# A change to a kernel

A Trainium2 kernel in Tile. Each change is traced through the code before it is run; then its result is given, and at the end why.

## The inputs

From the reference program:

~~~python
D_MODEL = 2048
BATCH = 1
SEQ = 1024
DEPTH = 1
GRID_W = 64
PLE_DIM = 256
D_ATTN = 1024
N_HEADS = 8
N_KV_HEADS = 2
HEAD_DIM = D_ATTN // N_HEADS
ROPE_THETA = 10000.0
Q_BLOCK = 128
D_SSM = 1024
SSM_GROUP = 16
N_SSM_GROUPS = D_SSM // SSM_GROUP
SSM_STATE = 64
DT_MIN = 0.001
DT_MAX = 0.1
D_MIX = D_ATTN + D_SSM
D_KV = N_KV_HEADS * HEAD_DIM
IN_SPLITS = (D_ATTN, D_KV, D_KV, D_ATTN, D_SSM, D_SSM)
D_IN = sum(IN_SPLITS)
EPS = 1e-6
kernel_name = "hybrid_gqa_axialrope_bis5_block"
~~~

The reference program's inputs, by name, type and shape:

~~~text
x: float32 [1, 1024, 2048]
p: float32 [1, 1, 1024, 256]
norm_mix: float32 [1, 2048]
w_in: float32 [1, 2048, 4608]
q_norm: float32 [1, 128]
k_norm: float32 [1, 128]
ssm_a_re: float32 [1, 2, 64, 64]
ssm_a_im: float32 [1, 2, 64, 64]
ssm_log_dt: float32 [1, 2, 64]
ssm_b_re: float32 [1, 2, 64, 64, 16]
ssm_b_im: float32 [1, 2, 64, 64, 16]
ssm_c_re: float32 [1, 2, 64, 16, 64]
ssm_c_im: float32 [1, 2, 64, 16, 64]
ssm_d: float32 [1, 1024]
w_glu: float32 [1, 1024, 2048]
b_glu: float32 [1, 2048]
w_out: float32 [1, 2048, 2048]
norm_ple: float32 [1, 2048]
w_ple_gate: float32 [1, 2048, 2048]
w_ple_proj: float32 [1, 256, 2048]
norm_final: float32 [2048]
~~~

## The kernel

This version passes the check below. Parts that the changes do not touch are left out, as marked.

~~~python
import math
from contextlib import ExitStack
import concourse.bass as bass
import concourse.tile as tile
from concourse import mybir
from concourse.masks import make_identity
from concourse._compat import with_exitstack
F32 = mybir.dt.float32
F32R = mybir.dt.float32r
I32 = mybir.dt.int32
ALU = mybir.AluOpType
AF = mybir.ActivationFunctionType
AX = mybir.AxisListType
SEQ = 1024
DM = 2048
KD = 16
HD = 128
NH = 8
NKV = 2
REP = NH // NKV
NG = 64
T = 8
C = 128
EPS = 1e-6
MAGIC = 12582912.0
# ... lines 26 to 30 left out
NPRM = 57
P_ER, P_EI, P_WR, P_WI, P_WN, P_RC, P_RS, P_CR, P_CI, P_RHO = 0, 8, 16, 24, 32, 40, 47, 54, 55, 56
class Lazy:
    def __init__(self, make):
        self.make, self.t = make, None
    def get(self):
        if self.t is None:
            self.t = self.make()
        return self.t
    def __getitem__(self, idx):
        return Lazy(lambda: self.get()[idx])
def ssm_params(nc, pool, are, aim, ldt, sgn, prm):
    ops = []
    def g(a):
        return a.get() if isinstance(a, Lazy) else a
    def new(dt=F32):
        return Lazy(lambda: pool.tile([128, NG], dt, name="sp", tag="sp", bufs=28))
    def pair():
        return Lazy(lambda: pool.tile([128, 2, NG], F32, name="sq", tag="sq", bufs=10))
    def tt(a, b, op, out=None, eng=nc.vector):
        out = new() if out is None else out
        ops.append(lambda: eng.tensor_tensor(g(out), g(a), g(b), op))
        return out
    def mul(a, b, out=None):
        return tt(a, b, ALU.mult, out)
    def ts(a, s1, op0, s2=None, op1=None, out=None):
        out = new() if out is None else out
        if s2 is None:
            ops.append(lambda: nc.vector.tensor_scalar(g(out), g(a), s1, None, op0))
        else:
            ops.append(lambda: nc.vector.tensor_scalar(g(out), g(a), s1, s2, op0, op1))
        return out
    def stt(a, s, b, op0, op1, out=None):
        out = new() if out is None else out
        ops.append(lambda: nc.vector.scalar_tensor_tensor(g(out), g(a), s, g(b), op0, op1))
        return out
    def rnd(a):
        return ts(ts(a, MAGIC, ALU.add), -MAGIC, ALU.add)
    def horner(x, coefs):
        acc = ts(x, coefs[-1], ALU.mult)
        for c in coefs[-2::-1]:
            acc = stt(acc, c, x, ALU.add, ALU.mult)
        return acc
    def pow2(n):
        t = ts(n, 127.0, ALU.add, 8388608.0, ALU.mult)
        i = new(I32)
        ops.append(lambda: nc.vector.tensor_copy(g(i), g(t)))
        return Lazy(lambda: g(i).bitcast(F32))
    def exp_parts(x):
        n = rnd(ts(x, 1.0 / math.log(2.0), ALU.mult))
        r = stt(n, -LN2_HI, x, ALU.mult, ALU.add)
        r = stt(n, -LN2_LO, r, ALU.mult, ALU.add)
        p = horner(r, [1.0 / math.factorial(k) for k in range(1, 9)])
        n1 = ts(n, -126.0, ALU.max, 127.0, ALU.min)
        n2 = ts(tt(n, n1, ALU.subtract), -126.0, ALU.max, 127.0, ALU.min)
        return p, pow2(n1), pow2(n2)
    def both(a):
        return Lazy(lambda: g(a)[:, None, :].to_broadcast((128, 2, NG)))
    def cmul(a, b, eng=nc.vector):
        t1 = tt(a, both(b[:, 0]), ALU.mult, pair(), eng)
        t2 = tt(a, both(b[:, 1]), ALU.mult, pair(), eng)
        out = pair()
        tt(t1[:, 0], t2[:, 1], ALU.subtract, out[:, 0], eng)
        tt(t1[:, 1], t2[:, 0], ALU.add, out[:, 1], eng)
        return out
    def col(j):
        return prm[:, :, j]
    def cols(part, j, step):
        return prm[part, :, j : j + step + 1 : step].rearrange("p g r -> p r g")
    def copy(out, a, eng=nc.vector):
        ops.append(lambda: eng.tensor_copy(g(out), g(a)))
    x = ts(ldt, -250.0, ALU.max, 150.0, ALU.min)
    p, f1, f2 = exp_parts(x)
# ... lines 104 to 114 left out
    r = stt(k, -PI3, r, ALU.mult, ALU.add)
    half = ts(k, 0.5, ALU.mult)
    d = tt(half, rnd(half), ALU.subtract)
    sg1 = stt(d, -8.0, d, ALU.mult, ALU.mult)
    sg = ts(sg1, 1.0, ALU.add)
# ... lines 120 to 124 left out
    cm1 = tt(mul(cm, sg), sg1, ALU.add)
    cs = ts(cm1, 1.0, ALU.add, out=u[:, 0])
    ph = u
    for _ in range(3):
# ... lines 129 to 134 left out
    ts(ph[:, 1], -1.0, ALU.mult, out=conj[:, 1])
    pl = nc.gpsimd
    for j in range(7):
        copy(cols(slice(0, 128), P_RC + j, P_RS - P_RC), rot, pl)
        if j < 6:
            rot = cmul(rot, rot, pl)
    lam = pair()
    l1 = tt(mul(em1, cs), cm1, ALU.add)
    li = mul(rho, sn, lam[:, 1])
    mul(rho, cs, lam[:, 0])
    den = tt(mul(lre, lre), mul(aim, aim), ALU.add)
    rden = new()
    ops.append(lambda: nc.vector.reciprocal(g(rden), g(den)))
    mul(tt(mul(l1, lre), mul(li, aim), ALU.add), rden, col(P_CR))
    mul(tt(mul(li, lre), mul(l1, aim), ALU.subtract), rden, col(P_CI))
# ... lines 150 to 152 left out
    e0 = pair()
    ops.append(lambda: nc.vector.memset(g(e0[:, 0]), 1.0))
    ops.append(lambda: nc.vector.memset(g(e0[:, 1]), 0.0))
    e = e0
    fw, bw = slice(0, 64), slice(64, 128)
    for n in range(T + 1):
        if n < T:
# ... lines 160 to 166 left out
        if n < T:
            e = cmul(e, lam) if n else lam
    return ops
class Kernel:
    NBIG = 33
    BUFS = {
        "W": 2, "tab": 1, "E": 1, "WT": 1, "r1": 1, "r2": 1, "vr": 1, "z": 1,
        "tz": 2, "tq": 2, "zz": 1, "t4": 1,
    }
    XRAW = ("tz", "tq", "zz", "t4")
    CYCLE = ("W", "W", "tab", "E", "WT", "r1", "r2", "vr", "z")
    W_DMA, W_SPLIT = 4, 2
    SSM_PERIOD = 13
    def __init__(self, ctx, tc, ins, out):
        self.tc, self.nc, self.ctx = tc, tc.nc, ctx
        self.i, self.out = ins, out
        def pool(name, **kw):
            return ctx.enter_context(tc.tile_pool(name=name, **kw))
# ... lines 185 to 187 left out
        self.sm = pool("sm", bufs=1)
# ... lines 189 to 192 left out
    def bg(self, gen):
        self.bgs.append(gen)
    def tick(self):
        for g in list(self.bgs):
            try:
                next(g)
            except StopIteration:
                self.bgs.remove(g)
    def drain(self):
        while self.bgs:
            self.tick()
    def b4(self, name, shape=(128, SEQ), dt=F32):
        return self.big.tile(list(shape), dt, name=name, tag="big")
    def t2k(self, tag, shape=(128, 512), dt=F32):
        pool = self.sm if tag in self.XRAW else self.sp
        return pool.tile(list(shape), dt, name=tag, tag=tag, bufs=self.BUFS[tag])
    def cyc(self, tags=CYCLE):
        self.ncyc += 1
        return self.t2k(tags[(self.ncyc - 1) % len(tags)])
    def psA(self, name):
        return self.ps.tile([128, SEQ], F32, name=name, tag="A", bufs=2)
    def psC(self, name, shape=(128, 512)):
        return self.ps.tile(list(shape), F32, name=name, tag="C", bufs=4)
    @staticmethod
    def half(h):
        return slice(512 * h, 512 * h + 512)
    def split(self, H, L, src, scale=None):
        nc = self.nc
        if scale is None:
            nc.scalar.copy(H, src)
            nc.vector.tensor_tensor(L, src, H.bitcast(F32), ALU.subtract)
        else:
            nc.scalar.activation(H, src, AF.Copy, scale=scale)
            nc.vector.scalar_tensor_tensor(L, src, scale, H.bitcast(F32), ALU.mult, ALU.subtract)
    def split_pool(self, H, L, src):
        nc = self.nc
        nc.gpsimd.tensor_copy(H, src)
        nc.gpsimd.tensor_tensor(L, src, H.bitcast(F32), ALU.subtract)
    def rsqrt(self, ss, n, out):
        nc = self.nc
        m = ss.shape[-1]
        w = self.t2k("tq", (128, 3, NH * T))
        v, r, t = w[:, 0, :m], w[:, 1, :m], w[:, 2, :m]
        nc.vector.tensor_scalar(v, ss, 1.0 / n, EPS, ALU.mult, ALU.add)
        nc.scalar.activation(r, v, AF.Sqrt)
        nc.vector.reciprocal(r, r)
        nc.vector.tensor_tensor(t, r, r, ALU.mult)
        nc.vector.tensor_tensor(t, t, v, ALU.mult)
        nc.vector.tensor_scalar(t, t, -0.5, 1.5, ALU.mult, ALU.add)
        nc.vector.tensor_tensor(out, r, t, ALU.mult)
    def colsum(self, sqs, more=None):
        pc = self.psC("cs")
        for i, sq in enumerate(sqs):
            for b in range(4):
                c, s = 4 * i + b, slice(128 * b, 128 * b + 128)
                self.nc.tensor.matmul(
                    pc[:, c : c + 1], sq[:, s], self.ones[:, 0:1], start=True, stop=more is None
                )
                if more is not None:
                    self.nc.tensor.matmul(pc[:, c : c + 1], more[i][:, s], self.ones[:, 0:1], start=False, stop=True)
        return pc[:, 0 : 4 * len(sqs)]
    def spread(self, cols):
        dg = self.t2k("tq", (128, 4, 128))
        for b in range(4):
            self.nc.vector.tensor_scalar(dg[:, b], self.ident, cols[:, b : b + 1], None, ALU.mult)
        return dg.rearrange("p b c -> p (b c)")
    def rows(self, dg):
        pc = self.psC("bc")
        self.nc.tensor.matmul(pc, self.ones, dg, start=True, stop=True)
        return pc
    def w_plan(self):
        q = []
        def tile_(w, nk):
            q.extend((w[:, 128 * j : 128 * min(j + 4, nk)], min(4, nk - j)) for j in range(0, nk, 4))
        w_in = self.i["w_in"]
        first = self.order[:2]
        for j in range(4):
            for kind, n in first:
                q.append((w_in[self.COL[kind] + n, :, self.half(j)], 4))
        for kind, n in self.order[2:]:
            tile_(w_in[self.COL[kind] + n], KD)
        for _ in range(2):
            for n in range(8):
# ... lines 276 to 285 left out
    def w_dma(self):
        src, k = self.wq[len(self.w_raw)]
        raw = self.wp.tile([128, 512], F32, name="wraw", tag="wraw", bufs=3)
        self.nc.sync.dma_start(raw[:, : k * 128], src)
        self.w_raw.append(raw)
    def w_split(self):
        n = len(self.w_hl)
        k = self.wq[n][1]
        H = self.wp.tile([128, 4, 128], F32R, name="wH", tag="wH", bufs=4)
        L = self.wp.tile([128, 4, 128], F32R, name="wL", tag="wL", bufs=4)
        self.split(H[:, :k], L[:, :k], self.w_raw[n].rearrange("p (k m) -> p k m", m=128)[:, :k])
        self.w_raw[n] = None
        self.w_hl.append((H, L))
    def w_next(self):
        n = self.wi
        while len(self.w_raw) < min(n + self.W_DMA + 1, len(self.wq)):
            while len(self.w_hl) < len(self.w_raw) - 2:
                self.w_split()
            self.w_dma()
        while len(self.w_hl) < min(n + self.W_SPLIT + 1, len(self.wq)):
            self.w_split()
        self.wi += 1
        r = self.w_hl[n]
        self.w_hl[n] = None
        return r
    def consts(self):
        nc, c = self.nc, self.const
        self.vec = c.tile([128, 80], F32, name="vec")
        nc.sync.dma_start(self.vec, self.i["vec"])
        self.g_mix = self.vec[:, 0:16]
        self.g_ple = self.vec[:, 16:32]
        self.g_fin = self.vec[:, 32:48]
        self.b_glu = self.vec[:, 48:64]
        self.g_q = self.vec[:, 64:65]
        self.g_k = self.vec[:, 65:66]
        self.ident = c.tile([128, 128], F32, name="ident")
        make_identity(nc, self.ident)
        self.ones = c.tile([128, 128], F32, name="ones")
        nc.gpsimd.memset(self.ones, 1.0)
        self.mask = c.tile([128, C], F32, name="mask")
        nc.gpsimd.memset(self.mask, 1.0)
        nc.gpsimd.memset(self.mask[0:64, 0:1], 0.0)
        nc.gpsimd.memset(self.mask[64:128, C - 1 : C], 0.0)
        self.dT = c.tile([64, NG], F32, name="dT")
        self.rope_t = c.tile([128, 2, 64], F32, name="rope_t")
        self.Bm = []
        for j in range(2):
            t = c.tile([128, 2, 2, 48], F32, name=f"Bm{j}")
            nc.gpsimd.memset(t, 0.0)
            self.Bm.append(t)
        self.rq = c.tile([128, NH * T], F32, name="rq")
        self.rqs = c.tile([128, NH * T], F32, name="rqs")
        self.rk = c.tile([128, T], F32, name="rk")
        self.xsq = c.tile([128, SEQ], F32, name="xsq")
    def scratch(self):
        def d(name, shape=(128, SEQ)):
            return self.dr.tile(list(shape), F32, name=name)
        self.d_u = [d(f"d_u{n}", (T, 128, C)) for n in range(8)]
        self.d_y = [d(f"d_y{n}", (T, 128, C)) for n in range(8)]
        self.d_ga = [d(f"d_ga{n}") for n in range(8)]
        self.d_gs = [d(f"d_gs{n}") for n in range(8)]
        self.d_q = [d(f"d_q{n}") for n in range(NH)]
        self.d_k = [d(f"d_k{n}") for n in range(NKV)]
        self.d_v = [d(f"d_v{n}") for n in range(NKV)]
        self.d_o = [d(f"d_o{n}") for n in range(NH)]
        self.d_h = [[d(f"d_h{f}_{n}", (128, 512)) for n in range(KD)] for f in range(2)]
        self.d_prm = d("d_prm", (128, NG, NPRM))
    def x_dma(self, k):
        if k >= KD:
            return
        for h in range(2):
            xt = self.xp.tile([128, 512], F32, name="xraw", tag="xraw", bufs=10)
            self.nc.sync.dma_start(xt, self.i["xT"][k][:, self.half(h)])
            self.xraw.append(xt)
    def x_split(self, k):
        nc = self.nc
        H = self.b4(f"hH{k}", dt=F32R)
        L = self.b4(f"hL{k}", dt=F32R)
        self.hH.append(H)
        self.hL.append(L)
        for h in range(2):
            s = self.half(h)
            xt = self.xraw.pop(0)
            self.split(H[:, s], L[:, s], xt, self.g_mix[:, k : k + 1])
            if k == 0:
                nc.scalar.activation(self.xsq[:, s], xt, AF.Square)
            else:
                sq = self.xp.tile([128, 512], F32, name="xq", tag="xq", bufs=4)
                eng = nc.vector if h else nc.gpsimd
                if h:
                    nc.scalar.activation(sq, xt, AF.Square)
                else:
                    nc.gpsimd.tensor_tensor(sq, xt, xt, ALU.mult)
                eng.tensor_tensor(self.xsq[:, s], self.xsq[:, s], sq, ALU.add)
    def x_rstd(self):
        self.rstd = self.xsq
        pc = self.colsum([self.xsq[:, self.half(h)] for h in range(2)])
        yield
        self.rsqrt(pc, DM, self.rk)
        dg = [self.spread(self.rk[:, 4 * h : 4 * h + 4]) for h in range(2)]
        for _ in range(4):
            yield
        for h in range(2):
            r = self.rows(dg[h])
            self.nc.vector.tensor_copy(self.xsq[:, self.half(h)], r)
        yield
    def mm_k(self, ps, w, kk, k):
        nc = self.nc
        H, L = w
        rH, rL = self.hH[k], self.hL[k]
        for h in range(2):
            s = self.half(h)
            nc.tensor.matmul(ps[h], H[:, kk, :], rH[:, s], start=(k == 0), stop=False)
            nc.tensor.matmul(ps[h], H[:, kk, :], rL[:, s], start=False, stop=False)
        for h in range(2):
            nc.tensor.matmul(ps[h], L[:, kk, :], rH[:, self.half(h)], start=False, stop=(k == KD - 1))
    def psA2(self, name):
        t = self.psA(name)
        return [t[:, 0:512], t[:, 512:1024]]
    def inproj(self, kind, n, ps=None):
        ps = self.psA2(f"z{kind}{n}") if ps is None else ps
        for k in range(KD):
            if k % 4 == 0:
                w = self.w_next()
            self.mm_k(ps, w, k % 4, k)
            self.tick()
        self.bg(getattr(self, "fin_" + kind)(n, ps))
    def evac(self, ps, h):
        z = self.t2k("tz")
        self.nc.vector.tensor_tensor(z, ps[h], self.rstd[:, self.half(h)], ALU.mult)
        return z, self.half(h)
    def fin_u(self, j, ps):
        for h in range(2):
            z, s = self.evac(ps, h)
            yield
            self.nc.sync.dma_start(
                self.d_u[j][4 * h : 4 * h + 4].rearrange("t f c -> f t c"), z.rearrange("p (t c) -> p t c", t=4)
            )
    def fin_gate(self, dst, ps):
        for h in range(2):
            z, s = self.evac(ps, h)
            self.nc.scalar.activation(z, z, AF.Silu)
            yield
            yield
            self.nc.sync.dma_start(dst[:, s], z)
    def fin_ga(self, j, ps):
        return self.fin_gate(self.d_ga[j], ps)
    def fin_gs(self, j, ps):
        return self.fin_gate(self.d_gs[j], ps)
    def fin_v(self, j, ps):
        nc = self.nc
        zs = [self.evac(ps, h) for h in range(2)]
        for _ in range(4):
            yield
        os_ = []
        for z, s in zs:
            pc = self.psC("vtr")
            for b in range(4):
                nc.tensor.transpose(pc[:, 128 * b : 128 * b + 128], z[:, 128 * b : 128 * b + 128], self.ident)
            o = self.t2k("tq")
            nc.scalar.copy(o, pc)
            os_.append((o, s))
            yield
        for o, s in os_:
            yield
            nc.sync.dma_start(self.d_v[j][:, s], o)
    def rope_ap(self, which, p, h):
        n = p.stop - p.start
        if p.start < 64:
            return self.rope_t[p, which, 0:16][:, None, :, None].to_broadcast((n, 4, 16, 8))
        a = self.rope_t[p, which, 32 * h : 32 * h + 32].rearrange("p (t j) -> p t j", t=4)
        return a[:, :, None, :].to_broadcast((n, 4, 16, 8))
    def rope(self, z, g, dst):
        nc = self.nc
        def v4(a):
            return a.rearrange("p (t b j) -> p t b j", t=4, j=8)
        nc.vector.tensor_scalar(z, z, g, None, ALU.mult)
        yield
        yield
        t2 = self.t2k("t4", (128, SEQ))
        for a in range(4):
            b = a ^ 1
            nc.sync.dma_start(t2[32 * b : 32 * b + 32], z[32 * a : 32 * a + 32])
        for _ in range(4):
            yield
        for h in range(2):
            s = self.half(h)
            for p in (slice(0, 64), slice(64, 128)):
                nc.vector.tensor_tensor(v4(t2[p, s]), v4(t2[p, s]), self.rope_ap(1, p, h), ALU.mult)
                nc.vector.tensor_tensor(v4(z[p, s]), v4(z[p, s]), self.rope_ap(0, p, h), ALU.mult)
                yield
            nc.vector.tensor_tensor(z[:, s], z[:, s], t2[:, s], ALU.add)
        yield
        yield
        nc.sync.dma_start(dst, z)
    def sumsq(self, ps):
        nc = self.nc
        z = self.t2k("zz", (128, SEQ))
        sqs = []
        for h in range(2):
            s = self.half(h)
            nc.vector.tensor_tensor(z[:, s], ps[h], self.rstd[:, s], ALU.mult)
            sq = self.t2k("tq")
            nc.scalar.activation(sq, z[:, s], AF.Square)
            sqs.append(sq)
        for _ in range(5):
            yield
        return z, self.colsum(sqs)
    def fin_q(self, j, ps):
        nc = self.nc
        z, pc = yield from self.sumsq(ps)
        nc.vector.tensor_copy(self.rq[:, T * j : T * j + T], pc)
        yield from self.rope(z, self.g_q, self.d_q[j])
        if j == NH - 1:
            self.rsqrt(self.rq, HD, self.rqs)
            nc.vector.tensor_scalar(self.rqs, self.rqs, HD ** -0.5, None, ALU.mult)
            nc.vector.tensor_scalar(self.rq, self.rqs, -1.0, None, ALU.mult)
    def fin_k(self, j, ps):
        nc = self.nc
        z, pc = yield from self.sumsq(ps)
        self.rsqrt(pc, HD, self.rk)
        for h in range(2):
            dg = self.spread(self.rk[:, 4 * h : 4 * h + 4])
            yield
            yield
            yield
            s = self.half(h)
            nc.vector.tensor_tensor(z[:, s], self.rows(dg), z[:, s], ALU.mult)
            yield
        yield from self.rope(z, self.g_k, self.d_k[j])
    def params(self, pool):
        nc = self.nc
        src = {}
        for k in ("a_re", "a_im", "ldt"):
            src[k] = pool.tile([128, NG], F32, name=k)
            nc.sync.dma_start(src[k], self.i[k])
        nc.sync.dma_start(self.dT[32:48], self.i["dT"])
        nc.sync.dma_start(self.rope_t, self.i["rope"])
        sgn = pool.tile([128, 1], F32, name="sgn")
        nc.gpsimd.memset(sgn[0:64], 1.0)
        nc.gpsimd.memset(sgn[64:128], -1.0)
        prm = pool.tile([128, NG, NPRM], F32, name="prm")
        for n, op in enumerate(ssm_params(nc, pool, src["a_re"], src["a_im"], src["ldt"], sgn, prm)):
            op()
            if n % 3 == 2:
                yield
        nc.sync.dma_start(self.d_prm, prm)
    def ssm_load(self, b):
        sm, nc = self.sp, self.nc
        pb = sm.tile([128, 2, NPRM], F32, name="pb", tag="pb", bufs=2)
        nc.sync.dma_start(pb, self.d_prm[:, 2 * b : 2 * b + 2, :])
        bc = sm.tile([128, 2, 4, 16], F32, name="bc", tag="bc", bufs=2)
        nc.sync.dma_start(bc, self.i["bc"][:, 2 * b : 2 * b + 2])
        return pb, bc
    def ssm_outer(self, dst, xr, xi, pb, cols):
        gp, sm = self.nc.gpsimd, self.sp
        sh = (128, 2, T, 16)
        m1 = sm.tile([128, 2, T, 16], F32, name="m1", tag="p1", bufs=1)
        m2 = sm.tile([128, 2, T, 16], F32, name="m2", tag="p2", bufs=1)
        def wide(a):
            return a[:, :, None, :].to_broadcast(sh)
        def pw(j):
            return pb[:, :, j : j + T][:, :, :, None].to_broadcast(sh)
        for ri, (ja, jb, op) in enumerate(cols):
            gp.tensor_tensor(m1, wide(xr), pw(ja), ALU.mult)
            gp.tensor_tensor(m2, wide(xi), pw(jb), ALU.mult)
            gp.tensor_tensor(dst[:, ri].rearrange("p g (t h) -> p g t h", t=T), m1, m2, op)
    def ssm_E(self, b, pb, bc):
        sm, gp = self.sp, self.nc.gpsimd
        m1 = sm.tile([128, 2, 16], F32, name="m1", tag="p1", bufs=1)
        m2 = sm.tile([128, 2, 16], F32, name="m2", tag="p2", bufs=1)
        bb = sm.tile([128, 2, 2, 16], F32, name="bb", tag="bb", bufs=1)
# ... lines 558 to 565 left out
        E = self.t2k("E", (128, 2, 2, 128))
        self.ssm_outer(E, bb[:, 0], bb[:, 1], pb, ((P_ER, P_EI, ALU.subtract), (P_EI, P_ER, ALU.add)))
        return E
    def ssm_W(self, b, pb, bc):
        sm, gp = self.sp, self.nc.gpsimd
        W = self.t2k("W", (128, 2, 2, 128))
        self.ssm_outer(W, bc[:, :, 2], bc[:, :, 3], pb, ((P_WR, P_WI, ALU.subtract), (P_WN, P_WR, ALU.subtract)))
        dd = sm.tile([64, 2, 16], F32, name="dd", tag="dd", bufs=1)
# ... lines 574 to 578 left out
        )
        tab = self.t2k("tab", (128, 2, 2, C))
        gp.memset(tab[:, 0, :, 0:1], 1.0)
        gp.memset(tab[:, 1, :, 0:1], 0.0)
        t1 = sm.tile([128, 2, 2, C // 2], F32, name="tb1", tag="p1", bufs=1)
        t2 = sm.tile([128, 2, 2, C // 2], F32, name="tb2", tag="p2", bufs=1)
# ... lines 585 to 594 left out
        d0 = sm.tile([128, 2, C], F32, name="d0", tag="d0", bufs=1)
# ... lines 596 to 603 left out
    def ssm_WT(self, E):
        nc = self.nc
        tr = self.psC("etr", (128, 2, 2, 128))
        for ri in range(2):
            for g in range(2):
                nc.tensor.transpose(tr[:, ri, g, :], E[:, ri, g, :], self.ident)
        WT = self.t2k("WT", (128, 2, 2, 128))
        nc.scalar.copy(WT, tr)
        return WT
    def ssm_U(self, b):
        U = self.sp.tile([128, 2, C], F32, name="U", tag="U", bufs=2)
        j, g0 = b // 4, (b % 4) * 32
        for g in range(2):
            self.nc.sync.dma_start(U[:, g, :], self.d_u[j][:, g0 + 16 * g : g0 + 16 * g + 16, :])
        return U
    def ssm(self):
        nc, sm = self.nc, self.sp
# ... lines 621 to 624 left out
        E = self.ssm_E(0, *ld[0])
        Wn = self.ssm_W(0, *ld[0])
        U = self.ssm_U(0)
        for _ in range(6):
            yield
        WT = self.ssm_WT(E)
        for _ in range(6):
            yield
        def f(a):
            return a.rearrange("p g c -> p (g c)")
        for b in range(nb):
# ... lines 636 to 638 left out
            V = self.psC("V", sh)
            for g in range(2):
                for ri in range(2):
                    nc.tensor.matmul(V[:, ri, C * g : C * g + C], WT[:, ri, g, :], U[:, g, :], start=True, stop=True)
            kp = self.psC("kp", (128, 2, T, 16))
            for g in range(2):
                for ri in range(2):
                    nc.tensor.matmul(kp[0:48, g], Bm[:, ri, g, :], W[:, ri, g, :], start=(ri == 0), stop=(ri == 1))
            cs = f(tab[:, 0])[:, None, :].to_broadcast(sh)
            sn = f(tab[:, 1])[:, None, :].to_broadcast(sh)
            t1, t2, vr, z = (self.t2k(tag, sh) for tag in ("r1", "r2", "vr", "z"))
            nc.vector.tensor_tensor(t1, V, cs, ALU.mult)
            nc.vector.tensor_tensor(t2, V, sn, ALU.mult)
            nc.vector.tensor_tensor(vr[:, 0], t1[:, 0], t2[:, 1], ALU.add)
            nc.vector.tensor_tensor(vr[:, 1], t1[:, 1], t2[:, 0], ALU.subtract)
            df = f(d0)
            N = 2 * C
# ... lines 656 to 670 left out
            k0 = sm.tile([16, 2, 16], F32, name="k0", tag="k0", bufs=1)
            nc.vector.tensor_tensor(k0, kp[32:48, :, 0, :], dd[32:48], ALU.add)
            ks = sm.tile([48, 2, T, 16], F32, name="ks", tag="ks", bufs=1)
# ... lines 674 to 676 left out
            if b + 1 < nb:
                E = self.ssm_E(b + 1, *ld[(b + 1) % 2])
            left -= 1
            yield
            u1, u2 = self.t2k("r1", sh), self.t2k("r2", sh)
            nc.vector.tensor_tensor(u1, z, cs, ALU.mult)
            nc.vector.tensor_tensor(u2, z, sn, ALU.mult)
            S = self.t2k("vr", sh)
# ... lines 685 to 690 left out
            kd = self.dr.tile([16, 2, 240], F32, name="kd", tag="kd", bufs=3)
# ... lines 692 to 696 left out
            M = sm.tile([128, 2, 128], F32, name="M", tag="M", bufs=1)
            for g in range(2):
                src = kd[:, g, :]
                nc.sync.dma_start(M[:, g, :], bass.AP(kd.tensor, src.offset, [[16, T], [480, 16], [1, 128]]))
            for _ in range(2):
                left -= 1
# ... lines 703 to 707 left out
            if b + 1 < nb:
                WT = self.ssm_WT(E)
# ... lines 710 to 713 left out
            Y = self.psC("Y", (128, 2, C))
            for g in range(2):
                nc.tensor.matmul(Y[:, g], M[:, g, :], U[:, g, :], start=True, stop=False)
                for ri in range(2):
                    nc.tensor.matmul(
                        Y[:, g], W[:, ri, g, :], S[:, ri, C * g : C * g + C], start=False, stop=(ri == 1)
                    )
            ys = sm.tile([128, 2, C], F32, name="ys", tag="ys", bufs=1)
# ... lines 722 to 729 left out
            if b + 1 < nb:
                U = Un
# ... lines 732 to 734 left out
    def load_split(self, name, src, raw, pool=False):
        H, L = self.b4(name + "H", dt=F32R), self.b4(name + "L", dt=F32R)
        raw = self.t2k(raw, (128, SEQ))
        self.nc.sync.dma_start(raw, src)
        yield
        for h in range(2):
            yield
            s = self.half(h)
            if pool:
                self.split_pool(H[:, s], L[:, s], raw[:, s])
            else:
                self.split(H[:, s], L[:, s], raw[:, s])
        self.att[name] = (H, L)
    def load_ga(self, h):
        ga = self.b4(f"ga{h}")
        self.nc.sync.dma_start(ga, self.d_ga[h])
        self.att[f"ga{h}"] = ga
    def attn_scores(self, b):
        nc, sm = self.nc, self.sp
# ... lines 754 to 756 left out
        S = self.psA(f"S{h}_{t}")
        qs = slice(C * t, C * t + C)
        for n in range(2):
            s = self.half(n)
            nc.tensor.matmul(S[:, s], qH[:, qs], kH[:, s], start=True, stop=False)
            nc.tensor.matmul(S[:, s], qH[:, qs], kL[:, s], start=False, stop=False)
        for n in range(2):
            s = self.half(n)
            nc.tensor.matmul(S[:, s], qL[:, qs], kH[:, s], start=False, stop=True)
        col = T * h + t
        mx = sm.tile([128, 4], F32, name="mx", tag="mx", bufs=6)
        return S, mx, col
    def attn_max(self, S, mx, col):
        nc = self.nc
        nc.vector.reduce_max(mx[:, 0:1], S, axis=AX.X)
        nc.vector.tensor_tensor(mx[:, 1:2], mx[:, 0:1], self.rq[:, col : col + 1], ALU.mult)
    def attn_exp(self, S, mx, col):
        P = self.b4(f"P{col}")
        self.nc.scalar.activation(
            P, S, AF.Exp, bias=mx[:, 1:2], scale=self.rqs[:, col : col + 1], accum_out=mx[:, 2:3]
        )
        return P, mx
    def attn_norm(self, P, mx):
        nc = self.nc
        nc.scalar.activation(P[:, 512:1024], P[:, 512:1024], AF.Copy, scale=mx[:, 3:4])
        nc.vector.tensor_scalar(P[:, 0:512], P[:, 0:512], mx[:, 3:4], None, ALU.mult)
    def attn_tr(self, P, PT, bi):
        nc = self.nc
        for hf in range(2):
            pc = self.psC("ptr", (128, 4, 128))
            for b in range(4):
                nc.tensor.transpose(pc[:, b], P[:, 512 * hf + 128 * b : 512 * hf + 128 * b + 128], self.ident)
            H, L = PT[hf]
            o = slice(128 * bi, 128 * bi + 128)
            nc.scalar.copy(H[:, :, o], pc)
            nc.vector.tensor_tensor(L[:, :, o], pc, H[:, :, o].bitcast(F32), ALU.subtract)
    def attn_pv(self, o, PT, h, hf):
        nc = self.nc
        vH, vL = self.att[f"v{h // REP}"]
        H, L = PT[hf]
        for k in range(4):
            kt = 4 * hf + k
            ks = slice(128 * kt, 128 * kt + 128)
            nc.tensor.matmul(o, vH[:, ks], H[:, k], start=(kt == 0), stop=False)
            nc.tensor.matmul(o, vH[:, ks], L[:, k], start=False, stop=False)
            nc.tensor.matmul(o, vL[:, ks], H[:, k], start=False, stop=(kt == 7))
    def attn_first(self):
        yield
        yield
        yield
        yield from self.load_split("k0", self.d_k[0], "zz")
        yield from self.load_split("q0", self.d_q[0], "t4")
        yield from self.load_split("v0", self.d_v[0], "zz")
        self.load_ga(0)
    def attn_next(self, h):
        if h % REP == 0:
            yield from self.load_split(f"k{h // REP}", self.d_k[h // REP], "zz", True)
            yield from self.load_split(f"v{h // REP}", self.d_v[h // REP], "t4", True)
        yield from self.load_split(f"q{h}", self.d_q[h], "zz" if h % 2 else "t4", True)
        self.load_ga(h)
    def attention(self):
        nc = self.nc
        NB = NH * T
        P, PT = {}, {}
        for b in range(NB + 4):
            if b < NB:
                h, t = b // T, b % T
                if t == 1 and h + 1 < NH:
                    self.bg(self.attn_next(h + 1))
                st = self.attn_scores(b)
# ... lines 827 to 833 left out
            if 0 <= c < NB:
                if c % 2 == 0:
                    PT[c // 2] = [
                        (self.b4("PTH", (128, 4, 256), F32R), self.b4("PTL", (128, 4, 256), F32R)) for _ in range(2)
                    ]
                self.attn_tr(P.pop(c)[0], PT[c // 2], c % 2)
            if 1 <= b <= NB:
                self.attn_norm(*P[b - 1])
# ... lines 842 to 845 left out
            if c >= 0:
                h, pr = c // T, (c % T) // 2
                if c % 2 == 0:
                    self.o_ps = self.psC("pv", (128, 256))
                self.attn_pv(self.o_ps, PT[c // 2], h, c % 2)
                if c % 2 == 1:
                    del PT[c // 2]
                    ga = self.att[f"ga{h}"]
                    s = slice(256 * pr, 256 * pr + 256)
                    nc.vector.tensor_tensor(ga[:, s], self.o_ps, ga[:, s], ALU.mult)
                    if pr == 3:
                        nc.sync.dma_start(self.d_o[h], ga)
            self.tick()
    def hl(self, name):
        return self.b4(name, (128, 2, 512), F32R)
    def mm_half(self, ps, nk, xs):
        nc = self.nc
        for k in range(nk):
            if k % 4 == 0:
                H, L = self.w_next()
# ... lines 866 to 868 left out
            x = xs[k]
            nc.tensor.matmul(ps, H[:, k % 4], x[:, 0], start=(k == 0), stop=False)
            nc.tensor.matmul(ps, H[:, k % 4], x[:, 1], start=False, stop=False)
            nc.tensor.matmul(ps, L[:, k % 4], x[:, 0], start=False, stop=(k == nk - 1))
            if k % 2:
                self.tick()
    def y_load(self, hf):
        raw = []
        for j in range(8):
            t = self.cyc()
            self.nc.sync.dma_start(
                t.rearrange("p (t c) -> p t c", t=4),
                self.d_y[j][4 - 4 * hf : 8 - 4 * hf].rearrange("t f c -> f t c"),
            )
            raw.append(t)
        return raw
    def y_gelu(self, raw):
        for t in raw:
            self.nc.scalar.activation(t, t, AF.Gelu_apprx_tanh)
    def y_first(self, raw):
        for _ in range(8):
            yield
        self.y_gelu(raw)
    def y_split(self, hf, raw, yg, pool=False):
        split = self.split_pool if pool else self.split
        for j in range(8):
            x = self.hl(f"yg{hf}_{j}")
            v = x.rearrange("p r (t c) -> p r t c", t=4)
            split(v[:, 0], v[:, 1], raw[j].rearrange("p (t c) -> p t c", t=4)[:, ::-1, :])
            yg[j] = x
            yield
    def o_load(self, hf, mix, js=range(8)):
        for j in js:
            t = self.cyc()
            self.nc.sync.dma_start(t, self.d_o[j][:, self.half(hf)])
            yield
            yield
            x = self.hl(f"ma{hf}_{j}")
            self.split(x[:, 0], x[:, 1], t)
            mix[j] = x
    def fin_glu(self, hf, n, pv, pg, gs, mix):
        nc = self.nc
        sg = self.t2k("tz")
        nc.scalar.activation(sg, pg, AF.Sigmoid, bias=self.b_glu[:, n + 8 : n + 9])
        nc.vector.scalar_tensor_tensor(sg, pv, self.b_glu[:, n : n + 1], sg, ALU.add, ALU.mult)
        nc.vector.tensor_tensor(sg, sg, gs, ALU.mult)
        yield
        x = self.hl(f"ms{hf}_{n}")
        self.split(x[:, 0], x[:, 1], sg)
        mix[8 + n] = x
    def fin_h(self, hf, n, ph, xr, hg):
        nc = self.nc
        acc = self.xsq[:, 0:512]
        nc.vector.tensor_tensor(xr, ph, xr, ALU.add)
        x = self.hl(f"hg{hf}_{n}")
        self.split(x[:, 0], x[:, 1], xr, self.g_ple[:, n : n + 1])
        hg[n] = x
        if n == 0:
            nc.scalar.activation(acc, xr, AF.Square)
        else:
            s2 = self.t2k("tz")
            nc.scalar.activation(s2, xr, AF.Square)
            nc.gpsimd.tensor_tensor(acc, acc, s2, ALU.add)
        yield
        nc.sync.dma_start(self.d_h[hf][n], xr)
    def h_rstd(self):
        yield
        yield
        pc = self.colsum([self.xsq[:, 0:512]])
        yield
        self.rsqrt(pc, DM, self.rk[:, 0:4])
        dg = self.spread(self.rk[:, 0:4])
        yield
        yield
        self.nc.vector.tensor_copy(self.xsq[:, 0:512], self.rows(dg))
    def fin_g(self, hf, n, pg, pp, ho, hp):
        nc = self.nc
        acc = self.xsq[:, 512:1024]
        t = self.t2k("tz")
        nc.vector.tensor_tensor(t, pg, self.xsq[:, 0:512], ALU.mult)
        nc.scalar.activation(t, t, AF.Sigmoid)
        last = hf == 1 and n == 15
        if last:
            nc.scalar.activation(self.rk[:, 0:1], self.ones[:, 0:1], AF.Sqrt)
        nc.vector.tensor_tensor(t, pp, t, ALU.mult)
        eng = nc.vector if last else nc.gpsimd
        eng.tensor_tensor(hp, ho, t, ALU.add)
        if last:
            self.last_sq = self.t2k("tq")
            nc.scalar.activation(self.last_sq, hp, AF.Square)
            return
        yield
        if n == 0:
            nc.scalar.activation(acc, hp, AF.Square)
        else:
            s2 = self.t2k("tq")
            nc.scalar.activation(s2, hp, AF.Square)
            nc.gpsimd.tensor_tensor(acc, acc, s2, ALU.add)
    def finish(self, hf, hs):
        nc = self.nc
        acc = self.xsq[:, 512:1024]
        if hf == 0:
            for _ in range(5):
                yield
        pc = self.colsum([acc], [self.last_sq] if hf == 1 else None)
        yield
        yield
        self.rsqrt(pc, DM, self.rk[:, 0:4])
        dg = self.spread(self.rk[:, 0:4])
        for _ in range(5):
# ... lines 979 to 981 left out
        for n in range(16):
            g = self.g_fin[:, n : n + 1]
            nc.vector.scalar_tensor_tensor(hs[n], hs[n], g, acc, ALU.mult, ALU.mult)
            nc.sync.dma_start(self.out[n][:, self.half(hf)], hs[n])
            if hf == 0:
                yield
    def p_load(self, hf, pT):
        for k in range(2):
            t = self.cyc()
            self.nc.sync.dma_start(t, self.i["pT"][k][:, self.half(hf)])
            yield
            x = self.hl(f"pt{hf}_{k}")
            self.split(x[:, 0], x[:, 1], t)
            pT[k] = x
    def back(self, hf, yg, mix):
        nc = self.nc
        sl = self.half(hf)
        for n in range(8):
            pv, pg = self.psC("gv"), self.psC("gg")
            gs = self.cyc()
            nc.sync.dma_start(gs, self.d_gs[n][:, sl])
            self.mm_half(pv, 8, yg)
            self.mm_half(pg, 8, yg)
            self.bg(self.fin_glu(hf, n, pv, pg, gs, mix))
        hg, hs, pT = {}, [], {}
        for n in range(16):
            ph = self.psC("ph")
            xr = self.cyc()
            nc.sync.dma_start(xr, self.i["xT"][n][:, sl])
            self.mm_half(ph, 16, mix)
            self.bg(self.fin_h(hf, n, ph, xr, hg))
            if n == 12:
                self.bg(self.p_load(hf, pT))
        nyg, nmix = {}, {}
        for n in range(16):
            if n % 2 == 0:
                hp = self.b4(f"h{hf}_{n}", (128, 2, 512))
            pg = self.psC("pg")
            ho = self.cyc()
            nc.sync.dma_start(ho, self.d_h[hf][n])
            if n == 0:
                self.bg(self.h_rstd())
            self.mm_half(pg, 16, hg)
            pp = self.psC("pp")
            self.mm_half(pp, 2, pT)
            hs.append(hp[:, n % 2])
            self.bg(self.fin_g(hf, n, pg, pp, ho, hs[n]))
            if hf == 0 and n == 10:
                raw = self.y_load(1)
            if hf == 0 and n == 11:
                self.y_gelu(raw)
                self.bg(self.y_split(1, raw, nyg))
        self.drain()
        self.bg(self.finish(hf, hs))
        return nyg, nmix
    COL = {"q": 0, "k": 8, "v": 10, "ga": 12, "u": 20, "gs": 28}
    order = [("u", j) for j in range(8)]
    for _a, _b in zip(
        [("k", 0), ("k", 1), ("v", 0), ("v", 1)] + [("q", j) for j in range(NH)],
        [("ga", j) for j in range(8)] + [("gs", j) for j in range(4)],
    ):
        order += [_a, _b]
    order += [("gs", j) for j in range(4, 8)]
    def run(self):
        self.hH, self.hL, self.xraw, self.att = [], [], [], {}
        self.consts()
        self.scratch()
        self.w_plan()
        first = [self.psA2("zf0"), self.psA2("zf1")]
        xpool = self.tc.tile_pool(name="xp", bufs=1)
        self.xp = xpool.__enter__()
        self.w_dma()
        self.x_dma(0)
        self.w_dma()
        self.x_dma(1)
        self.x_dma(2)
        self.x_dma(3)
        self.w_split()
        self.x_split(0)
        self.x_split(1)
        for k in range(KD):
            if k % 4 == 0:
                w = [self.w_next(), self.w_next()]
            for n in range(2):
                self.mm_k(first[n], w[n], k % 4, k)
            self.x_dma(k + 4)
            if k + 2 < KD:
                self.x_split(k + 2)
        xpool.__exit__(None, None, None)
        prm_pool = self.tc.tile_pool(name="prm", bufs=1)
        pool = prm_pool.__enter__()
        params = self.params(pool)
        next(params)
        third = [self.psC("zt0"), self.psC("zt1")]
        kind, j = self.order[2]
        for k in range(KD):
            if k % 4 == 0:
                w = self.w_next()
            self.mm_k(third, w, k % 4, k)
            if k == 10:
                self.bg(params)
            if k == 1:
                self.bg(self.x_rstd())
            if k == 8:
                for n in range(2):
                    self.bg(getattr(self, "fin_" + self.order[n][0])(self.order[n][1], first[n]))
            self.tick()
        self.bg(getattr(self, "fin_" + kind)(j, third))
        for i, (kind, j) in enumerate(self.order[3:]):
            if i == 5:
                assert params not in self.bgs
                prm_pool.__exit__(None, None, None)
                self.sp = self.ctx.enter_context(self.tc.tile_pool(name="ssm", bufs=1))
                self.ssm_gen = self.ssm()
                self.bg(self.ssm_gen)
            if i == len(self.order) - 4:
                assert self.ssm_gen not in self.bgs
                raw = self.y_load(0)
                self.bg(self.attn_first())
                self.bg(self.y_first(raw))
            self.inproj(kind, j)
        self.drain()
        yg, mix = {}, {}
        for b in self.attention():
            if b == T * (NH - 1) + 2:
                self.bg(self.y_split(0, raw, yg, True))
            elif b == NH * T + 3:
                self.bg(self.o_load(0, mix))
        for hf in range(2):
# ... lines 1111 to 1116 left out
def kernel_body(ctx: ExitStack, tc: tile.TileContext, ins: dict, out: bass.AP):
    with tc.manual_schedule():
        Kernel(ctx, tc, ins, out).run()
# ... lines 1120 to 1122 left out
    def tok(m):
        d = m.shape[-1]
        return m.reshape(C, T, d).transpose(2, 1, 0).reshape(d // 128, 128, SEQ)
    def w(m):
        k, n = m.shape
        return m.reshape(k // 128, 128, n // 128, 128).transpose(2, 1, 0, 3).reshape(n // 128, 128, k)
    def vec(v):
        return v.reshape(-1, 128).T
    def st(m):
        return m.transpose(0, 2, 1).reshape(128, NG)
# ... lines 1133 to 1169 left out
def unlayout(o):
    import numpy as np
    return np.ascontiguousarray(o.reshape(DM, T, C).transpose(2, 1, 0).reshape(1, SEQ, DM))
_INS = ["xT", "pT", "w_in", "w_glu", "w_out", "w_gate", "w_proj", "vec", "dT", "a_re", "a_im", "ldt", "bc", "rope"]
def kernel(**inputs):
# ... lines 1175 to 1181 left out
    for name in _INS:
        arr = laid[name]
        arrays[f"in_{name}_dram"] = arr
        aps[name] = nc.dram_tensor(
            f"in_{name}_dram", arr.shape, _mybir.dt.from_np(arr.dtype), kind="ExternalInput"
        ).ap()
    out = nc.dram_tensor("out_0_dram", (KD, 128, SEQ), _mybir.dt.float32, kind="ExternalOutput").ap()
# ... lines 1189 to 1193 left out
~~~

## The check

Each version is built for the chip and then run in the instruction-level simulator with its race detector on. The run must end, and the outputs must be finite and agree with the reference within bounds. A version can fail by a data race, a semaphore race, a deadlock, NaN or inf, wrong values, a read of memory that it has not written, or a refusal by the build. The simulator fills memory that was never written with NaN and refuses most reads of bytes that still belong to an earlier tile. Tile gives a tile its slot at its first write; tiles of one tag take their slots in the order in which the code first writes them, while other ready work may be reordered; a deadlock over slots is found when the kernel is built.

## Change 1, to the kernel above

~~~diff
--- before.py
+++ after.py
@@ -322,6 +322,8 @@
         make_identity(nc, self.ident)
         self.ones = c.tile([128, 128], F32, name="ones")
         nc.gpsimd.memset(self.ones, 1.0)
+        self.ones_r = c.tile([128, 1], F32R, name="ones_r")
+        nc.vector.tensor_copy(self.ones_r, self.ones[:, 0:1])
         self.mask = c.tile([128, C], F32, name="mask")
         nc.gpsimd.memset(self.mask, 1.0)
         nc.gpsimd.memset(self.mask[0:64, 0:1], 0.0)
@@ -358,25 +360,29 @@
             self.nc.sync.dma_start(xt, self.i["xT"][k][:, self.half(h)])
             self.xraw.append(xt)
     def x_split(self, k):
-        nc = self.nc
         H = self.b4(f"hH{k}", dt=F32R)
         L = self.b4(f"hL{k}", dt=F32R)
         self.hH.append(H)
         self.hL.append(L)
         for h in range(2):
             s = self.half(h)
-            xt = self.xraw.pop(0)
-            self.split(H[:, s], L[:, s], xt, self.g_mix[:, k : k + 1])
+            self.split(H[:, s], L[:, s], self.xraw[2 * k + h], self.g_mix[:, k : k + 1])
+    def x_sq(self, k):
+        nc = self.nc
+        for h in range(2):
+            s = self.half(h)
+            xt = self.xraw[2 * k + h]
+            self.xraw[2 * k + h] = None
             if k == 0:
                 nc.scalar.activation(self.xsq[:, s], xt, AF.Square)
+                continue
+            sq = self.xp.tile([128, 512], F32, name="xq", tag="xq", bufs=4)
+            if h:
+                nc.scalar.activation(sq, xt, AF.Square)
             else:
-                sq = self.xp.tile([128, 512], F32, name="xq", tag="xq", bufs=4)
-                eng = nc.vector if h else nc.gpsimd
-                if h:
-                    nc.scalar.activation(sq, xt, AF.Square)
-                else:
-                    nc.gpsimd.tensor_tensor(sq, xt, xt, ALU.mult)
-                eng.tensor_tensor(self.xsq[:, s], self.xsq[:, s], sq, ALU.add)
+                nc.gpsimd.tensor_tensor(sq, xt, xt, ALU.mult)
+            eng = nc.vector if h else nc.gpsimd
+            eng.tensor_tensor(self.xsq[:, s], self.xsq[:, s], sq, ALU.add)
     def x_rstd(self):
         self.rstd = self.xsq
         pc = self.colsum([self.xsq[:, self.half(h)] for h in range(2)])
@@ -481,16 +487,25 @@
     def sumsq(self, ps):
         nc = self.nc
         z = self.t2k("zz", (128, SEQ))
-        sqs = []
+        pc = self.psC("cs", (128, T))
         for h in range(2):
             s = self.half(h)
             nc.vector.tensor_tensor(z[:, s], ps[h], self.rstd[:, s], ALU.mult)
+        for h in range(2):
+            s = self.half(h)
             sq = self.t2k("tq")
             nc.scalar.activation(sq, z[:, s], AF.Square)
-            sqs.append(sq)
-        for _ in range(5):
-            yield
-        return z, self.colsum(sqs)
+            hl = self.t2k("t4", (128, 2, 512), F32R)
+            self.split(hl[:, 0], hl[:, 1], sq)
+            for _ in range(6):
+                yield
+            for b in range(4):
+                t, c = 4 * h + b, slice(128 * b, 128 * b + 128)
+                for r in range(2):
+                    nc.tensor.matmul(
+                        pc[:, t : t + 1], hl[:, r, c], self.ones_r, start=(r == 0), stop=(r == 1)
+                    )
+        return z, pc
     def fin_q(self, j, ps):
         nc = self.nc
         z, pc = yield from self.sumsq(ps)
@@ -506,9 +521,8 @@
         self.rsqrt(pc, HD, self.rk)
         for h in range(2):
             dg = self.spread(self.rk[:, 4 * h : 4 * h + 4])
-            yield
-            yield
-            yield
+            for _ in range(5):
+                yield
             s = self.half(h)
             nc.vector.tensor_tensor(z[:, s], self.rows(dg), z[:, s], ALU.mult)
             yield
@@ -1037,11 +1051,11 @@
     COL = {"q": 0, "k": 8, "v": 10, "ga": 12, "u": 20, "gs": 28}
     order = [("u", j) for j in range(8)]
     for _a, _b in zip(
-        [("k", 0), ("k", 1), ("v", 0), ("v", 1)] + [("q", j) for j in range(NH)],
-        [("ga", j) for j in range(8)] + [("gs", j) for j in range(4)],
+        [("k", 0), ("k", 1), ("v", 0)] + [("q", j) for j in range(NH)],
+        [("ga", j) for j in range(8)] + [("gs", j) for j in range(3)],
     ):
         order += [_a, _b]
-    order += [("gs", j) for j in range(4, 8)]
+    order += [("gs", j) for j in range(3, 8)] + [("v", 1)]
     def run(self):
         self.hH, self.hL, self.xraw, self.att = [], [], [], {}
         self.consts()
@@ -1058,7 +1072,9 @@
         self.x_dma(3)
         self.w_split()
         self.x_split(0)
+        self.w_split()
         self.x_split(1)
+        self.x_sq(0)
         for k in range(KD):
             if k % 4 == 0:
                 w = [self.w_next(), self.w_next()]
@@ -1067,6 +1083,8 @@
             self.x_dma(k + 4)
             if k + 2 < KD:
                 self.x_split(k + 2)
+            if k + 1 < KD:
+                self.x_sq(k + 1)
         xpool.__exit__(None, None, None)
         prm_pool = self.tc.tile_pool(name="prm", bufs=1)
         pool = prm_pool.__enter__()
~~~

### Trace

1. The hunks, in order.
- `consts`: adds `ones_r`, [128, 1] F32R, written by a VectorE copy from `self.ones[:, 0:1]`.
- `x_split`/`x_sq`: the squaring leaves `x_split`; `xraw` is indexed `2 * k + h`; tags `xraw` (10 slots), `xq` (4), and `xsq`.
- `sumsq`: `pc` becomes a [128, 8] tile of tag C, created first; `sq` (tag `tq`, 2 slots) is split into `hl` (tag `t4`, 1 slot, F32R); 16 matmuls with a one-column F32R moving operand; 12 yields replace 5.
- `fin_k`: 5 yields per half replace 3.
- `order`: `("v", 1)` moves last.
- `run`: one more `w_split()`, `x_sq(0)`, and `x_sq(k + 1)` per trip.

2. Are the indices of `xraw` right? `x_dma(k)` appends two tiles for k = 0..15 in order and nothing pops, so entry `2k + h` is chunk k, half h. `x_split(k)` is traced in trip k-2 and `x_sq(k)`, which sets the entry to None, in trip k-1. The split therefore always sees a live tile. `x_sq` runs for 0 before the loop and 1..15 in trips 0..14, each once, with chunk 0 writing `xsq` first.

3. Do 10 `xraw` slots still suffice? Trip 0: chunks 0..3 are loaded, chunk 0 is fully read, `x_dma(4)` takes slots 9 and 10. Trip 1: `x_dma(5)` needs chunk 0's slots, free. Trip 2: `x_dma(6)` needs chunk 1's, squared in trip 0. Trip 11: `x_dma(15)` needs chunk 10's, squared in trip 9. Live at each DMA: chunks k+1..k+4, 8 tiles. Every releasing read is traced ahead of the DMA that waits on it.

4. The extra `w_split()`: two `w_dma()` calls precede it, so `w_raw[1]` exists. First `w_next`, n = 0: raw 2 and 3 load (`w_hl` has 2, not below 0 or 1), then with 4 raw, 2 < 2 is false and raw 4 loads. With `bufs=3`, raw 3 reuses raw 0's slot and raw 4 reuses raw 1's, both split. Then entry 2 is split, and n = 1 splits entry 3: four `wH` slots in use, matching `bufs=4`. Only the timing of split 1 moved.

5. `order`: 8 u, 22 zipped, 5 gs and `v1` give 36 entries, each once. `w_plan` walks `self.order`, so weights follow. At `i == len(self.order) - 4` = 32 the entry is `order[35]` = `v1`. `attn_first` loads only `k0`, `q0`, `v0`, `ga0`. `v1` is read in `attn_next(4)`, after `self.drain()` has traced `fin_v(1)`'s store. The tick count before the `ssm_gen` assert stays 27 × 16.

6. Slots of `zz` and `t4` by tick. Each `inproj` is 16 ticks, and a k or q finisher recurs after 32 at the closest. `fin_k`: `sumsq` yields 12, the spread loop 12, `rope` 2 + 4 + 4 + 2 = 12; total 36, with the final `dma_start(dst, z)` on tick 37. The old total was 5 + 8 + 12 = 25. Order here is k0, ga0, k1, ga1, so `fin_k(1)` starts on tick 33 of `fin_k(0)`. Its first line writes a new `zz` tile on VectorE, with one slot.

7. `fin_k(0)` in detail: `g` multiply on tick 25, `t2` DMAs on 27, VectorE rope products on 31, 32, 33, 34, the last add on 35, store on 37. In tick 33 `fin_k(1)` traces `tensor_tensor(z[:, s], ps[h], self.rstd...)` on VectorE. That write needs the `zz` slot, whose release needs the VectorE ops of ticks 34 and 35 on the old `z`, traced later. Its `hl` likewise needs `t4` while `t2` is read through tick 35, with the ScalarE copy and VectorE subtract waiting. The kernel is built under `tc.manual_schedule()`. If that keeps trace order on VectorE, whose queue the Trainium skill's "PSUM — Partial Sum Buffer" gives as strict FIFO, this is a cycle. If ready work may move ahead, the old ops do not depend on the new ones and the cycle opens. Which holds is not printed; a build-time deadlock is possible here.

8. `fin_q`: 12 + 12 yields, store on tick 25, below 32. `hl` of half 0 is read by matmuls on tick 7 before `hl` of half 1 is written; `t2` follows on tick 15. `fin_q(7)` is `order[28]`, finished long before `attn_first` takes `zz` and `t4`. No overlap arises for q.

9. Accumulation in `pc`. Each column t is a pair, `start` on r = 0 and `stop` on r = 1, consecutive on TensorE. A later `start` clears bits of the bank, not data, and earlier columns are complete by then. Columns 0..7 are all written by tick 13, before the copy or `rsqrt` reads them. `pc` is first written on tick 7 and released on tick 13. SSM tiles V, kp, etr and Y share the four C slots; their allocation timing is partly left out, so slot pressure cannot be counted.

10. Values: `sq` = H + L, both times 1.0, summed over 128 partitions, equal to the old column sum up to F32R rounding. `ones_r` is written in `consts` after the memset, before any read. `hl` is 2 × 512 × 4 = 4096 bytes, equal to `t2`, so `t4` does not grow.

11. Legality of the new matmul. The stationary is `hl[:, r, c]`, F32R, 128 columns; the moving operand is `ones_r`, F32R with one element per partition; the output is one fp32 PSUM column at byte offset 4t, so odd t starts off an 8-byte line. Every printed F32R matmul of the passing kernel has a moving size of 256 or 512, while every one-column matmul (`colsum`) is plain F32. This form is new. The Trainium skill does not say what free size or output alignment float32r needs; it notes 8-byte PSUM lines and that float32r forces special column-group handling. Nothing printed closes this suspicion, and a check on it would fire when the instruction is traced or lowered.

12. Weighing. Steps 2 to 5, 8 and 10 close, and step 9 but for the slot pressure. Two suspicions stay open. The `zz`/`t4` overlap of step 7 is a deadlock only if trace order is held, and would be found in scheduling. The one-element float32r matmul is present on every schedule, and a check in the instruction builder would be met earlier, during tracing of `fin_k(0)` on tick 7; a check at lowering would come after scheduling. Neither is proven from printed lines. The forecast is a build refusal of the float32r matmul, with deadlock a close second and a pass unlikely.

Verdict before the run: the build refuses it (chance of passing: 14 in 100).

### Result

The version deadlocked.

~~~text
DeadlockException: Deadlock detected!
Tile zz_2888 (needed by I-2890, InstTensorTensor from kernel.py::493) is waiting for a slot of tag 'zz' (without tag= or offset=, a tile's tag is its name) of pool 'sm' (bufs=1); all of that tag's slots are held by zz_2281.
Tile dd_3009 (needed by I-3010, InstTensorTensor from kernel.py::588) is waiting for a slot of tag 'dd' (without tag= or offset=, a tile's tag is its name) of pool 'ssm' (bufs=1); all of that tag's slots are held by dd_2752.
If the tiles on a line above must be live at the same time, raise bufs= for their tag or give some of them another tag.
  line 1207, in kernel: with _tile.TileContext(nc) as tc:
~~~

## Trying a fix

Step 7 found this. `zz_2888`, wanted by the VectorE multiply of `sumsq` (line 493), is `fin_k(1)`'s; holder `zz_2281` is `fin_k(0)`'s, still unfinished on tick 33. The `dd_3009` line is likely fallout: releasing `dd_2752` needs VectorE, stuck behind I-2890.

~~~diff
--- before.py
+++ after.py
@@ -522,5 +522,5 @@
         for h in range(2):
             dg = self.spread(self.rk[:, 4 * h : 4 * h + 4])
-            for _ in range(5):
+            for _ in range(3):
                 yield
             s = self.half(h)
~~~

`fin_k` now yields 12 + 8 + 12 = 32 times. The last add falls on tick 31 and the store on tick 33, where `fin_k(0)` precedes `fin_k(1)` in `bgs`. Every release of `zz` and `t4` is therefore traced before the new writes, with no tick to spare. `fin_q` needs only 25. No space is added. What remains is the one-column F32R matmul, which passed tracing but not yet lowering or simulation; a pass is likely. Chance of passing: 80 in 100.

The patched version was refused by the build.

~~~text
DOES NOT COMPILE: (Matmult: I-2354)Source Kernel "kernel:"File "kernel.py",line 505 [INTERNAL_ERROR] [NCC_IXCG864] ISA check failed
 6# 0x000055BFE6E6859B in bin/walrus_driver
[cut]
~~~

### A second try, on top of the first

The first fault is gone: no deadlock is reported, and a fault it hid now shows, the one step 11 suspected. I-2354 at line 505 is the `nc.tensor.matmul` of `sumsq`; code generation refuses it with NCC_IXCG864. The message is cut and names no violated rule. Change 1 brought the form in: `ones_r` gives an F32R moving operand of one element, and the output is the single column `t`, so every odd `t` starts at 4t bytes, off an 8-byte line. The printed F32R matmuls of the passing kernel move 256 or 512 columns. An odd count or start is the likely offence. The repair has to supply an even, aligned shape while staying in F32R: four columns of ones, output `pc[:, t]` of a [128, 8, 4] tile, and column 0 returned. Plain F32 would undo the change's aim.

~~~diff
--- before.py
+++ after.py
@@ -323,6 +323,6 @@
         self.ones = c.tile([128, 128], F32, name="ones")
         nc.gpsimd.memset(self.ones, 1.0)
-        self.ones_r = c.tile([128, 1], F32R, name="ones_r")
-        nc.vector.tensor_copy(self.ones_r, self.ones[:, 0:1])
+        self.ones_r = c.tile([128, 4], F32R, name="ones_r")
+        nc.vector.tensor_copy(self.ones_r, self.ones[:, 0:4])
         self.mask = c.tile([128, C], F32, name="mask")
         nc.gpsimd.memset(self.mask, 1.0)
@@ -488,5 +488,5 @@
         nc = self.nc
         z = self.t2k("zz", (128, SEQ))
-        pc = self.psC("cs", (128, T))
+        pc = self.psC("cs", (128, T, 4))
         for h in range(2):
             s = self.half(h)
@@ -504,7 +504,7 @@
                 for r in range(2):
                     nc.tensor.matmul(
-                        pc[:, t : t + 1], hl[:, r, c], self.ones_r, start=(r == 0), stop=(r == 1)
+                        pc[:, t], hl[:, r, c], self.ones_r, start=(r == 0), stop=(r == 1)
                     )
-        return z, pc
+        return z, pc[:, :, 0]
     def fin_q(self, j, ps):
         nc = self.nc
~~~

Each output is four contiguous fp32 at 16t bytes, an even count on an 8-byte line. The tile takes 128 bytes of its 2 KiB bank, and `ones_r` grows by 12 bytes per partition. The four columns hold equal sums, and the [128, 8] view keeps `shape[-1]` at 8 for `rsqrt`. The refused rule is unnamed, so a minimum width could still refuse it, and no numbers have been seen yet; a pass is likelier than not. Chance of passing: 82 in 100.

The patched version passed the check.

The run confirms the repair in the simulator; the patched version was not run on a chip. It cures both faults: `zz` is stored before `fin_k(1)` writes it, and the matmul lowers. Whether the count, the start or both offended is not separated, and four columns are not shown to be the least. It gives up two added yields per half of `fin_k`; the six yields in `sumsq` were another place.

## Why change 1 failed

Step 7 left open whether later VectorE work may pass the blocked `zz` write. The deadlock, with the code's `tc.manual_schedule()`, shows that it did not: when a tag's slots are all held, the releasing operations of at least one of them must not stand behind the next first write in that write's engine order, nor wait on work that does. The passing kernel yielded 5 + 8 + 12 = 25 times in `fin_k` and stored on tick 26, before the next k finisher's tick 33.

The second rule comes from the runs: code generation refuses the F32R matmul whose moving operand has one element and whose output is one PSUM column, and accepts the one with four columns at 16-byte steps. They do not name the condition. Plain F32 in `colsum` kept the passing kernel's one-column sums clear of it.

On a chip. The build stops while the instructions are being ordered, so no program exists and nothing reaches a chip.

The trace in hindsight. Step 7 found the cycle and its ticks are right, but it stopped at "Which holds is not printed; a build-time deadlock is possible here." The printed `with tc.manual_schedule():` and the hand-placed yields pointed to an order that follows the trace, with a one-slot `zz` rewritten before its last VectorE reads.

Step 11's suspicion was sound: the one-column F32R matmul was refused once the deadlock was gone. Step 12 erred over which fault shows first. It reckoned with a check that "would be met earlier, during tracing"; tracing accepted the matmul, and the refusal came in code generation. Its other branch, "a check at lowering would come after scheduling", is what happened. The verdict of a refusal therefore named a real fault, but not the one that stopped this version.

To carry over. When a change adds yields to a background generator in a manually scheduled Tile kernel, count the tick of its last use of each tag whose slots it fills against the tick at which the next generator first writes that tag. An overlap deadlocks where that last use, or work that it waits for, stands behind the new write on the write's engine, and no other slot of the tag can come free first. Such a deadlock shows before a refusal at lowering, and can hide it: after curing it, still compare each new matmul's dtype, width and output start with forms that are known to build.
